# A change to a kernel

A Trainium2 kernel in raw Bass. Each change is traced through the code before it is run; then its result is given, and at the end why.

## The inputs

From the reference program:

~~~python
D_MODEL = 1024
BATCH = 1
SEQ = 256
DEPTH = 2
DEC_BATCH = 8
DEC_SEQ = 4
PAST_LEN = 1024
PAGE_SIZE = 128
N_A_LAYERS = DEPTH // 2
N_B_LAYERS = DEPTH - N_A_LAYERS
D_RNN = D_MODEL
LRU_HEADS = 8
LRU_BW = D_RNN // LRU_HEADS
CONV_W = 4
LRU_C = 8.0
N_HEADS = 16
QK_NOPE = 64
QK_ROPE = 32
V_HEAD = 64
KV_LORA = 256
Q_LORA = 512
ROPE_THETA = 10000.0
SOFTMAX_SCALE = (QK_NOPE + QK_ROPE) ** -0.5
Q_BLOCK = 128
PEER_HEADS = 8
PEER_KEYS = 128
PEER_EXPERTS = PEER_KEYS * PEER_KEYS
PEER_DK = 256
PEER_TOPK = 16
PEER_BLOCK = 256
RMS_EPS = 1e-6
NEG_INF = -1e30
kernel_name = 'yoco_rglru_mla_peer_step'
~~~

The reference program's inputs, by name, type and shape:

~~~text
x_prompt: float32 [1, 256, 1024]
x_sample: float32 [8, 4, 1024]
cache_ckv: float32 [80, 128, 256]
cache_krope: float32 [80, 128, 32]
page_table: int32 [8, 8]
state_h: float32 [8, 1, 1024]
state_conv: float32 [8, 1, 3, 1024]
ln_mix: float32 [2, 1024]
ln_ffn: float32 [2, 1024]
ln_final: float32 [1024]
lru_w_in: float32 [1, 1024, 2048]
lru_conv_w: float32 [1, 4, 1024]
lru_conv_b: float32 [1, 1024]
lru_gate_a_w: float32 [1, 8, 128, 128]
lru_gate_a_b: float32 [1, 1024]
lru_gate_x_w: float32 [1, 8, 128, 128]
lru_gate_x_b: float32 [1, 1024]
lru_lambda: float32 [1, 1024]
lru_w_out: float32 [1, 1024, 1024]
kv_norm: float32 [1024]
w_dkv: float32 [1024, 256]
ckv_norm: float32 [256]
w_kr: float32 [1024, 32]
w_uk: float32 [256, 16, 64]
w_uv: float32 [256, 16, 64]
mla_w_dq: float32 [1, 1024, 512]
mla_q_norm: float32 [1, 512]
mla_w_uq: float32 [1, 512, 1536]
mla_w_o: float32 [1, 1024, 1024]
peer_w_q: float32 [2, 1024, 2048]
peer_subkeys: float32 [2, 8, 2, 128, 128]
peer_u: float32 [2, 16384, 1024]
peer_v: float32 [2, 16384, 1024]
~~~

## The kernel

This version passes the check below. Parts that the changes do not touch are left out, as marked.

~~~python
from contextlib import ExitStack
import numpy as np
import concourse.bass as bass
from concourse import mybir
F32 = mybir.dt.float32
F32R = mybir.dt.float32r
U32 = mybir.dt.uint32
I32 = mybir.dt.int32
ALU = mybir.AluOpType
ACT = mybir.ActivationFunctionType
AX_X = mybir.AxisListType.X
P = 128
D = 1024
DC = D // P
SEQ, DB, DS = 256, 8, 4
NSAMP = DB * DS
TOK = SEQ + NSAMP
PAST, PAGE = 1024, 128
NPAGES = PAST // PAGE
NPOOL = 80
CONV = 4
HIST = CONV - 1
HEADS, NOPE, ROPE, VH = 16, 64, 32, 64
LAT, QLORA = 256, 512
LC, QC = LAT // P, QLORA // P
SCALE = float(NOPE + ROPE) ** -0.5
PH, KEYS, TOPK = 8, 128, 16
EPS = 1e-6
NEG = -1e30
LOWEST = -3.0e38
BLOCKS = [(0, 128), (128, 128), (256, NSAMP)]
NG = SEQ // 4
FIRST_G = P - 4 - NG
LATE = P - FIRST_G
EXPERTS = KEYS * KEYS
SLOT_STEPS = PH * TOPK // 4
ROW_BUFS = 4
SLOTS_ALL = 2 * P + SLOT_STEPS
SLOTS = 4
TILE = 1024
HALF = TILE // 2
PHASES = [("w_x", 8), ("w_gate", 8), ("w_out", 8), ("wq0", 16), ("u0", 128), ("v0", 128),
          ("kv", 4), ("w_dq", 4), ("w_uq", 8), ("w_o", 8), ("wq1", 16), ("u1", 128), ("v1", 128)]
FIRST = {}
NTILES = 0
# ... lines 46 to 48 left out
COUNT = dict(PHASES)
SPLIT = {}
# ... lines 51 to 53 left out
        SPLIT[_name] = _n
        _n += 2 * _k
QROWS = 16 + P
XBW = HIST + SEQ + DB * (HIST + DS)
SCW = SEQ + DB * (1 + DS)
G_MIX0, G_FFN0, G_MIX1, G_FFN1, G_FIN, G_KV, G_CKV, G_Q = 0, 8, 16, 24, 32, 40, 48, 50
NGAIN = 54
C_W, C_B, C_GA, C_GX, C_LAM = 0, 32, 40, 48, 56
NLRU = 64
class Steps:
    def __init__(self, eng, sem):
        self.eng, self.sem, self.n = eng, sem, 0
    def __call__(self, ins):
        self.n += 1
        ins.then_inc(self.sem, 1)
        self.eng.wait_ge(self.sem, self.n)
def build(nc, a, o):
    with ExitStack() as ctx:
        BASE = (nc.sbuf_base + 63) // 64 * 64
        HBW = P * SEQ
        NX = HBW
        R0 = NX + 4 * TILE
        RAW = R0 + 4608
        HL = RAW + SLOTS * TILE
        KON = HL + 4 * TILE
        def at(name, word, shape, dt=F32):
            return nc.alloc_sbuf_tensor_at(name, shape, dt, offset=BASE + 4 * word)
        def sem(name):
            return ctx.enter_context(nc.semaphore(name))
        raw = [at(f"raw{s}", RAW + s * TILE, [P, TILE]) for s in range(SLOTS)]
        hi = [at(f"hi{s}", HL + s * TILE, [P, HALF], F32R) for s in range(4)]
        lo = [at(f"lo{s}", HL + s * TILE + HALF, [P, HALF], F32R) for s in range(4)]
        X = at("X", KON, [P, DC, TOK])
        E = at("E", KON + 2304, [P, SLOTS_ALL])
        CM = at("CM", KON + 2592, [P, SLOTS_ALL])
        SE = at("SE", KON + 3072, [P, SLOT_STEPS], U32)
        SG = at("SG", KON + 3104, [P, SLOT_STEPS])
        SA = at("SA", KON + 3136, [P, SLOT_STEPS])
# ... lines 92 to 96 left out
        SQ = at("SQ", HL, [P, DC, TOK])
        ones = at("ones", HL + 2304, [P, P])
        RT = at("RT", HL + 2432, [P, TOK])
        RV = at("RV", HL + 2720, [P, TOK])
        SQF = at("SQF", NX, [P, DC, TOK])
        onesF = at("onesF", NX + 2304, [P, P])
        RTF = at("RTF", NX + 2432, [P, TOK])
        RVF = at("RVF", NX + 2720, [P, TOK])
        XN = at("XN", 25600, [P, DC, TOK])
        XB = at("XB", 0, [P, DC, XBW])
        XC = at("XC", 2560, [P, DC, TOK])
        GATE = at("GATE", 4864, [P, DC, TOK])
        RG = at("RG", 7168, [P, DC, TOK])
        IG = at("IG", 9536, [P, DC, TOK])
        LA = at("LA", 11840, [P, DC, SCW])
        LB = at("LB", 14208, [P, DC, SCW])
        LH = at("LH", 16576, [P, DC, SCW])
        Y = at("Y", 18944, [P, DC, TOK])
# ... lines 115 to 120 left out
        SP = at("SP", 28224, [P, 10, DC])
        HS = at("HS", 28352, [P, DC, 1 + DB])
        CV = at("CV", 28480, [P, DC, (1 + DB) * HIST])
        HB = at("HB", 0, [P, P, SEQ])
        XR = at("XR", NX, [P, D])
        ACC = at("ACC", NX, [P, D])
        XREP = at("XREP", NX + D, [P, DC * P])
        rows = [at(f"rows{b}", w, [P, D]) for b, w in enumerate((NX + D, NX + 2 * D, R0 + 2 * D, R0 + 3 * D))]
        XH = at("XH", R0, [P, DC, TOK], F32R)
        XL = at("XL", R0 + 2304, [P, DC, TOK], F32R)
        XGH = at("XGH", 0, [P, DC, TOK], F32R)
        XGL = at("XGL", 2304, [P, DC, TOK], F32R)
        XP = at("XP", 15328, [P, DC, TOK])
        QT = at("QT", 17632, [P, 2 * PH, TOK])
        SK = at("SK", 22240, [P, 2 * PH, KEYS])
        FREE_Q = 15328 // SEQ
        S = at("S", 24288, [P, 36, KEYS])
        FREE_S = 24288 // SEQ
# ... lines 139 to 141 left out
        CAND = at("CAND", W0 + 768, [P, PH, TOPK, TOPK])
        CS = at("CS", W0 + 2816, [P, PH, TOPK])
        CP = at("CP", W0 + 2944, [P, PH, TOPK], U32)
        CA = at("CA", W0 + 3072, [P, 2, PH * TOPK], U32)
        CF = at("CF", W0 + 3328, [P, 2, PH * TOPK])
        EE = at("EE", W0 + 3584, [P, 2, PH * TOPK])
        ZS = at("ZS", W0, [P, SLOTS_ALL // TOPK])
        assert W0 + 3840 <= HBW
        IT = at("IT", KON + 2304, [P, SEQ])
        JT = at("JT", KON + 2560, [P, SEQ])
        GT = at("GT", KON + 2816, [P, SEQ])
        EU = at("EU", NX + D, [P, SEQ], U32)
        IU = at("IU", NX + D + SEQ, [P, SEQ], U32)
        JU = at("JU", NX + D + 2 * SEQ, [P, SEQ], U32)
        ohi = [at(f"ohi{b}", NX + D + 512 * b, [P, 4, P]) for b in range(2)]
        ohj = [at(f"ohj{b}", NX + 2 * D + 512 * b, [P, 4, P]) for b in range(2)]
        WH = [at(f"WH{b}", NX + 3 * D + SEQ * b, [P, SEQ], F32R) for b in range(2)]
        WL = [at(f"WL{b}", NX + 3 * D + 2 * SEQ + SEQ * b, [P, SEQ], F32R) for b in range(2)]
        YT = at("YT", R0, [P, 2, D])
        PAGEW = 2 * LAT + PAGE
        pg = [at(f"pg{x}", x * NPAGES * PAGEW, [P, NPAGES, PAGEW]) for x in range(4)]
        M0 = 4 * NPAGES * PAGEW
        XM = at("XM", M0, [P, DC, TOK])
        AO = at("AO", M0, [P, DC, TOK])
        CT = at("CT", M0 + 2304, [P, LC, TOK])
        KR = at("KR", M0 + 2880, [P, TOK])
        KT = at("KT", M0 + 3168, [P, TOK])
        CN = at("CN", M0 + 3168, [NSAMP, LAT])
        M1 = M0 + 3456
        CQ = at("CQ", M1, [P, QC, TOK])
        CQN = at("CQN", M1 + 1152, [P, QC, TOK])
        CR = at("CR", M1 + 1152, [P, LC, TOK])
        QLS = at("QLS", M1, [P, LC, DB, HEADS * DS])
        QR = at("QR", M0, [ROPE, 2, HEADS, NSAMP])
        M2 = M1 + 2304
        QN = at("QN", M2, [P, HEADS // 2, TOK])
        QRC = at("QRC", M2 + 2304, [P, HEADS // 2, TOK])
        OL = at("OL", M1 + 1024, [P, LC, HEADS, NSAMP])
# ... lines 180 to 183 left out
        PS = [at(f"PS{b}", M3 + 1056 * b, [P, PAST + NSAMP]) for b in range(2)]
        PTS = at("PTS", M3 + 2112, [P, NPAGES + 1, P])
        OS = at("OS", M3 + 3264, [P, LAT])
        QRP = at("QRP", M3 + 3520, [ROPE, DB, HEADS * DS])
        M4 = M3 + 6144
        XNK = at("XNK", M4, [P, DC, TOK])
        KN = at("KN", M4, [P, HEADS // 2, SEQ])
        VV = at("VV", M4 + 2048, [P, 2, HEADS * VH])
# ... lines 192 to 196 left out
        PP = [at(f"PP{b}", HL + 512 * b, [P, 512]) for b in range(4)]
        PT = [at(f"PT{b}", HL + 2048 + 512 * b, [P, 512]) for b in range(4)]
        COS = at("COS", KON + 2304, [P, TOK])
        SIN = at("SIN", KON + 2592, [P, TOK])
        QROT = at("QROT", KON + 2880, [P, TOK])
        causal = at("causal", M4 + 4352, [P, P])
        ps = [ctx.enter_context(nc.psum_tensor(f"ps{b}", [P, 512], F32)) for b in range(8)]
        ips = ps[5][:, 0:P]
        VP = ps[4][:, 0:PH * TOPK]
        FP = ps[4][:, PH * TOPK:3 * PH * TOPK]
# ... lines 207 to 223 left out
        hi_ready, lo_ready, mm_done, h_evac = map(sem, ("hi_ready", "lo_ready", "mm_done", "h_evac"))
# ... lines 225 to 230 left out
        oh_ready, g_done, g_used, h_late, one_ready = map(sem, (
            "oh_ready", "g_done", "g_used", "h_late", "one_ready"))
        kr_ready, ct_ready, cnt_done, cn_ready, qr_ready, qr_in = map(sem, (
            "kr_ready", "ct_ready", "cnt_done", "cn_ready", "qr_ready", "qr_in"))
        sc_done, nm_ready, p_exp, p_ready, pt_done, pt_ready, pv_done, ol_ready = map(sem, (
            "sc_done", "nm_ready", "p_exp", "p_ready", "pt_done", "pt_ready", "pv_done", "ol_ready"))
        gate_ready = sem("gate_ready")
        k_done, k_evac, vv_done, vv_evac, ao_ready, ot_done = map(sem, (
            "k_done", "k_evac", "vv_done", "vv_evac", "ao_ready", "ot_done"))
        y_fin, qs_ready, kv_free = sem("y_fin"), sem("qs_ready"), sem("kv_free")
        PLAIN, EVAC = {}, {}
        n = 0
        for name, k in [("w_x", 8), ("gates", 16), ("w_gate", 8), ("w_out", 8), ("kv", 4), ("w_dq", 4),
                        ("w_uq", 8), ("q_lat", 4), ("v_up", 1), ("w_o", 8)]:
# ... lines 245 to 247 left out
        def last_use(phase, k):
            if phase in SPLIT:
                return lo_ready, SPLIT[phase] + 2 * k + 2
            return proj_done, PLAIN[phase] + k + 1
# ... lines 252 to 255 left out
            def load(t, s):
                src = a["stream"][t] if isinstance(t, int) else \
                    a["stream"][bass.ds(t, 1)].rearrange("a p f -> (a p) f")
                sp.dma_start(raw[s][:], src).then_inc(raw_full[s], 16)
# ... lines 260 to 262 left out
                def load_pages(b):
                    numbers = [sp.value_load(pages[0:1, n:n + 1], min_val=0, max_val=NPOOL - 1)
                               for n in range(b * NPAGES, (b + 1) * NPAGES)]
                    x = b % 4
                    if b >= 4:
                        sp.wait_ge(pv_done, (b - 4) // 2 + 1)
                    for j, number in enumerate(numbers):
                        page = a["pool"][bass.ds(number, 1)].rearrange("a p f -> (a p) f")
                        sp.dma_start(pg[x][:, j, :], page).then_inc(page_in[x], 16)
# ... lines 272 to 297 left out
        def _(pe):
            def full(phase, i, s):
                pe.wait_ge(raw_full[s], i * 16 + 16 * (FIRST[phase] // SLOTS + 1))
            def norm_chunk(k, c):
                if c == 0:
                    pe.wait_ge(ones_ready, k + 1)
                pe.wait_ge(sq_ready, N_BEFORE[k] + c + 1)
                last = c == N_CHUNKS[k] - 1
                one, sq = (onesF, SQF) if k in FFN_NORMS else (ones, SQ)
                mm = pe.matmul(ps[7][:, 0:TOK], one[:], sq[:, c, :], start=c == 0, stop=last)
                if last:
                    mm.then_inc(ss_done, 1)
            def norm(k):
                for c in range(N_CHUNKS[k]):
                    norm_chunk(k, c)
            def add_and_norm(phase, xin, come, k):
                project(phase, xin, come=come, follow=lambda t: norm_chunk(k, t - 2) if t >= 2 else None)
                norm_chunk(k, DC - 2)
                norm_chunk(k, DC - 1)
# ... lines 317 to 336 left out
            def experts(l):
                def three_passes(i, s, phase, row, after_late=False):
                    xh, xl = (XGH, XGL) if phase[0] == "w" else (XH, XL)
                    if after_late:
                        pe.wait_ge(h_late, i * SLOTS + LATE * l + s - 3 - FIRST_G)
                    elif not isinstance(i, int) or row + s - 3 > 0:
                        pe.wait_ge(h_evac, i * SLOTS + row + s - 3)
                    for half in range(2):
                        k = 2 * s + half
                        pe.wait_ge(lo_ready, i * (2 * SLOTS) + SPLIT[phase] + k + 1)
                        for c in range(4 * half, 4 * half + 4):
                            if phase[0] == "w" and isinstance(i, int) and s == 0:
                                pe.wait_ge(xgl_ready, DC * l + c + 1)
                            w = slice((c % 4) * P, (c % 4 + 1) * P)
                            h, r = hi[k % 4][:, w], lo[k % 4][:, w]
                            n = TOK if phase[0] == "w" else SEQ
                            pe.matmul(ps[s][:, 0:n], h, xh[:, c, 0:n], start=c == 0, stop=False)
                            pe.matmul(ps[s][:, 0:n], h, xl[:, c, 0:n], start=False, stop=False)
                            mm = pe.matmul(ps[s][:, 0:n], r, xh[:, c, 0:n], start=False, stop=c == DC - 1)
                        mm.then_inc(mm_done, 1)
                wq = f"wq{l}"
                for s in range(SLOTS):
                    three_passes(0, s, wq, QROWS * l)
                with pe.Fori(1, COUNT[wq] // SLOTS) as i:
                    for s in range(SLOTS):
                        three_passes(i, s, wq, QROWS * l)
                pe.wait_ge(h_evac, QROWS * l + 16)
                pe.wait_ge(sk_in, 16 * (l + 1))
                def bank(unit):
                    k = S_UNITS * l + unit
                    if k >= 4:
                        pe.wait_ge(s_evac, k - 3)
                    return ps[4 + k % 4]
# ... lines 370 to 391 left out
                u = f"u{l}"
                def u_tiles(i0, i1):
                    with pe.Fori(i0, i1) as i:
                        for s in range(SLOTS):
                            three_passes(i, s, u, QROWS * l + 16)
# ... lines 397 to 400 left out
                pe.wait_ge(gates_done, l + 1)
                for bk, src in ((6, E), (7, CM)):
                    for nb in range(2):
                        mm = pe.transpose(ps[bk][:, nb * P:(nb + 1) * P], src[:, nb * P:(nb + 1) * P], ident[:])
                    mm.then_inc(tr_done, 1)
                u_tiles(AT_TURN, FIRST_G // SLOTS)
                def g_batch(i, s):
                    b = (i - FIRST_G // SLOTS) * SLOTS + s
                    pe.wait_ge(oh_ready, b + NG * l + 1)
                    if not isinstance(i, int) or s >= 2:
                        pe.wait_ge(g_used, b + NG * l - 1)
                    for t in range(4):
                        mm = pe.matmul(gbank[s % 2][:, t * P:(t + 1) * P], ohi[s % 2][:, t, :], ohj[s % 2][:, t, :],
                                       start=True, stop=True)
                    mm.then_inc(g_done, 1)
                for s in range(SLOTS):
                    three_passes(FIRST_G // SLOTS, s, u, QROWS * l + 16)
                    g_batch(FIRST_G // SLOTS, s)
                with pe.Fori(FIRST_G // SLOTS + 1, P // SLOTS - 1) as i:
                    for s in range(SLOTS):
                        three_passes(i, s, u, QROWS * l + 16, True)
                        g_batch(i, s)
                for s in range(SLOTS):
                    three_passes(P // SLOTS - 1, s, u, QROWS * l + 16, True)
                def v_tile(i, s, first, last):
                    for half in range(2):
                        k = 2 * s + half
                        if first:
                            pe.wait_ge(g_used, NG * (l + 1))
                        pe.wait_ge(lo_ready, i * (2 * SLOTS) + SPLIT[f"v{l}"] + k + 1)
                        for nb in range(2):
                            t = slice(nb * P, (nb + 1) * P)
                            for n, (w, x) in enumerate(((WH, hi), (WL, hi), (WH, lo))):
                                mm = pe.matmul(ps[4 + 2 * half + nb][:], w[s % 2][:, t], x[k % 4][:],
                                               start=first and n == 0, stop=last and n == 2, skip_group_check=True)
                        mm.then_inc(mm_done, 1)
                for s in range(SLOTS):
                    v_tile(0, s, s == 0, False)
# ... lines 439 to 505 left out
            for t in range(8):
                i, s = divmod(t, SLOTS)
                full("w_uq", i, s)
                pe.wait_ge(proj_evac, EVAC["w_uq"] + (t - 3 if t < 4 else 4))
                if t < 4:
                    pe.wait_ge(vv_evac, t + 1)
# ... lines 512 to 540 left out
            def d_turn(d):
                for par in range(2):
                    pe.wait_ge(p_ready, of_duo(d, par))
                    if d >= 1:
                        pe.wait_ge(pt_ready, of_duo(d - 1, par))
                    for k in range(4):
                        mm = pe.transpose(ps[4 + par][:, k * P:(k + 1) * P],
                                          PP[2 * (d % 2) + par][:, k * P:(k + 1) * P], ident[:])
                    mm.then_inc(pt_done, 1)
# ... lines 550 to 571 left out
                def queries(b):
                    return [QLS[:, c, b, :] for c in range(LC)] + [QRP[:, b, :]]
# ... lines 574 to 588 left out
            def s_turn(j):
                bk = 3 * (j % 2)
                pe.wait_ge(p_ready, of_pair(j, 2))
                to = bk if j else 6
                for n in range(NPAGES):
                    pe.transpose(ps[to + n // 4][:, (n % 4) * P:(n % 4 + 1) * P], PS[j % 2][:, n * P:(n + 1) * P], ident[:])
                pe.transpose(ps[bk + 2][0:NSAMP, P:2 * P], PS[j % 2][:, PAST:PAST + NSAMP], ident[:]).then_inc(pt_done, 1)
# ... lines 596 to 609 left out
            def s_back(j):
                pe.wait_ge(os_ready, j + 1)
                if j:
                    pe.wait_ge(ol_ready, j)
                for c in range(LC):
                    mm = pe.transpose(ps[7][:, c * P:(c + 1) * P], OS[:, c * P:(c + 1) * P], ident[:])
                mm.then_inc(ot_done, 1)
# ... lines 617 to 659 left out
        def _(act):
            link = Steps(act, act_step)
            def square(k, src, came, meanwhile=None, order=None):
                for c in range(N_CHUNKS[k]):
                    came(c)
                    act.activation(SQ[:, c, :], src[:, order[c] if order else c, :], ACT.Square)\
                        .then_inc(sq_ready, 1)
                if meanwhile:
                    meanwhile()
                act.wait_ge(ms_ready, k + 1)
                act.activation(RV[:], RV[:], ACT.Sqrt).then_inc(sqrt_ready, 1)
            def evacuate(phase, write):
                def tile(i, s):
                    act.wait_ge(proj_done, i * SLOTS + PLAIN[phase] + s + 1)
                    write(i * SLOTS + s, s).then_inc(proj_evac, 1)
                with act.Fori(0, COUNT[phase] // SLOTS) as i:
                    for s in range(SLOTS):
                        tile(i, s)
            def at_chunk(t, k):
                return t[:, bass.ds(k, 1), :].rearrange("p a n -> p (a n)")
            def experts(l):
                kn = (1, 5)[l]
                added = EVAC[("w_out", "w_o")[l]]
                def split(i, s, phase):
                    act.wait_ge(raw_full[s], i * 16 + 16 * (FIRST[phase] // SLOTS + 1))
                    for half in range(2):
                        k = 2 * s + half
                        if not (isinstance(i, int) and SPLIT[phase] + 2 * SLOTS * i + k - 3 <= 0):
                            act.wait_ge(mm_done, i * (2 * SLOTS) + SPLIT[phase] + k - 3)
                        act.activation(hi[k % 4][:], raw[s][:, half * HALF:(half + 1) * HALF], ACT.Copy)\
                            .then_inc(hi_ready, 1)
                wq = f"wq{l}"
                for c in range(DC):
                    act.wait_ge(proj_evac, added + c + 1)
                    act.activation(SQF[:, c, :], X[:, c, :], ACT.Square).then_inc(sq_ready, 1)
                    act.wait_ge(xg_ready, DC * l + c + 1)
                    act.activation(XGH[:, c, :], XP[:, c, :], ACT.Copy).then_inc(xgh_ready, 1)
                    if c == DC - 2:
                        split(0, 0, wq)
# ... lines 699 to 704 left out
                for t in range(SLOTS, COUNT[wq]):
                    split(t // SLOTS, t % SLOTS, wq)
                    if t - SLOTS < DC:
                        c = t - SLOTS
                        act.wait_ge(xn_ready, (XN_FFN0, XN_FFN1)[l] + c + 1)
                        act.activation(XH[:, c, :], XP[:, c, :], ACT.Copy).then_inc(xh_ready, 1)
                def gelu(i, s):
                    act.activation(at_chunk(HB, i * SLOTS + s), ps[s % SLOTS][:, 0:SEQ], ACT.Gelu_apprx_tanh)\
                        .then_inc(h_evac, 1)
                def h_tile(i, s):
                    split(i, s, f"u{l}")
                    if not (isinstance(i, int) and SLOTS * i + s < 2):
                        gelu(i, s - 2)
                h_tile(0, 0)
                h_tile(0, 1)
                for unit in range(S_UNITS):
                    k = S_UNITS * l + unit
                    act.wait_ge(s_done, k + 1)
                    if unit in (1, 2):
                        act.activation(XR[:, (unit - 1) * 512:unit * 512], ps[4 + k % 4][:], ACT.Copy).then_inc(s_evac, 1)
                    else:
                        dst = 32 if unit == 0 else 4 * (unit - 3)
                        act.activation(S[:, dst:dst + 4, :], ps[4 + k % 4][:].rearrange("p (q k) -> p q k", q=4),
                                       ACT.Copy).then_inc(s_evac, 1)
                h_tile(0, 2)
                h_tile(0, 3)
                def h_tiles(i0, i1):
                    with act.Fori(i0, i1) as i:
                        for s in range(SLOTS):
                            h_tile(i, s)
                h_tiles(1, AT_EXP)
                act.wait_ge(topk_done, 3 * (l + 1))
                act.activation(CM[:], CM[:], ACT.Exp).then_inc(ex_ready, 1)
                h_tiles(AT_EXP, FIRST_G // SLOTS)
                def late_gelu(i, s):
                    t = ps[s % SLOTS][:, 0:SEQ]
                    act.activation(t, t, ACT.Gelu_apprx_tanh).then_inc(h_evac, 1)
                def late_tile(i, s):
                    split(i, s, f"u{l}")
                    late_gelu(i, s - 2)
                h_tile(FIRST_G // SLOTS, 0)
                h_tile(FIRST_G // SLOTS, 1)
                for s in (2, 3):
                    late_tile(FIRST_G // SLOTS, s)
                with act.Fori(FIRST_G // SLOTS + 1, P // SLOTS) as i:
                    for s in range(SLOTS):
                        late_tile(i, s)
                def v_tile(i, s):
                    if not (isinstance(i, int) and i == 0 and s < 2):
                        act.wait_ge(mm_done, i * (2 * SLOTS) + SPLIT[f"v{l}"] + 2 * s - 2)
                    act.activation(WH[s % 2][:], at_chunk(HB, i * SLOTS + s), ACT.Copy)
                    split(i, s, f"v{l}")
                def v_tiles(i0, i1):
                    with act.Fori(i0, i1) as i:
                        for s in range(SLOTS):
                            v_tile(i, s)
                act.wait_ge(g_used, NG * (l + 1))
                for s in range(2):
                    v_tile(0, s)
                    act.wait_ge(mm_done, SPLIT[f"u{l}"] + 2 * (P - 2 + s + 1))
                    late_gelu(P // SLOTS - 1, s + 2)
                v_tile(0, 2)
                v_tile(0, 3)
                act.wait_ge(h_late, LATE * (l + 1))
                v_tiles(1, SA_TILE // SLOTS)
                act.wait_ge(row_used, 2 * SLOT_STEPS * l + SLOT_STEPS)
                act.activation(SA[:], SA[:], ACT.Gelu_apprx_tanh).then_inc(act_done, 1)
                v_tiles(SA_TILE // SLOTS, P // SLOTS)
                act.wait_ge(mm_done, SPLIT[f"v{l}"] + 2 * P)
                for half in (1, 0):
                    act.activation(YT[:, 0, half * 512:(half + 1) * 512], ps[4 + 2 * half][:], ACT.Copy).then_inc(yt_act, 1)
            for t, name in ((gains, "gains"), (ident, "ident"), (sel, "sel"), (iota, "iota")):
                act.dma_start(t[:], a[name]).then_inc(const_in, 16)
# ... lines 778 to 800 left out
            def gate_inputs(*chunks):
                for c in chunks:
                    act.wait_ge(proj_done, PLAIN["w_gate"] + c + 1)
                    act.activation(GATE[:, c, :], ps[c % SLOTS][:, 0:TOK], ACT.Copy).then_inc(proj_evac, 1)
            act.wait_ge(z_ready, 1)
            act.activation(LA[:, :, 0:SEQ], RG[:, :, 0:SEQ], ACT.Exp)
# ... lines 807 to 824 left out
            def load_mla():
                act.dma_start(pages[:], a["pages"]).then_inc(table_in, 16)
                for t, name in ((COS, "cos"), (SIN, "sin"), (QROT, "qrot"), (causal, "causal"), (wukn, "wukn"), (wuv, "wuv"),
                                (wuk, "wuk"), (smask, "smask")):
                    act.dma_start(t[:], a[name]).then_inc(mla_in, 16)
# ... lines 830 to 839 left out
            act.wait_ge(kr_ready, 1)
            act.activation(CN[:], ps[4][0:NSAMP, 0:LAT], ACT.Copy).then_inc(cn_ready, 1)
            square(4, CQ, lambda c: act.wait_ge(proj_evac, EVAC["w_dq"] + 4))
            act.wait_ge(ct_ready, 1)
            act.dma_start(o["ckv"], CT[:]).then_inc(out_dma, 16)
            act.dma_start(o["kr"], KR[0:ROPE, :]).then_inc(out_dma, 16)
            for t in range(HEADS // 2):
                act.wait_ge(k_done, t + 1)
                act.activation(KN[:, t, :], ps[5 + t % 2][:, 0:SEQ], ACT.Copy).then_inc(k_evac, 1)
            act.wait_ge(qr_ready, 1)
            for q in range(4):
# ... lines 851 to 853 left out
            for t in range(4):
                act.wait_ge(proj_done, PLAIN["w_uq"] + 4 + t + 1)
                act.activation(QN[:, 2 * t, :], ps[t][:, 0:TOK], ACT.Copy)
                act.activation(QN[:, 2 * t + 1, :], ps[4 + t][:, 0:TOK], ACT.Copy).then_inc(proj_evac, 1)
            for p in range(4):
                c, par = divmod(p, 2)
# ... lines 860 to 876 left out
            def d_turn(d):
                for par in range(2):
                    act.wait_ge(pt_done, of_duo(d, par))
                    if d >= 2:
                        act.wait_ge(pv_done, 2 + d - 1)
                    act.activation(PT[2 * (d % 2) + par][:], ps[4 + par][:], ACT.Copy).then_inc(pt_ready, 1)
            def s_exp(j):
                bk = 3 * (j % 2)
                act.wait_ge(nm_ready, of_pair(j, 1))
                st = sstat[:, j % 2]
                for k in range(2):
                    act.activation(PS[j % 2][:, 512 * k:512 * k + 512], ps[bk + k][:], ACT.Exp,
                                   bias=st[:, 1, 0:1], scale=SCALE, accum_out=st[:, 2, k:k + 1])
                act.activation(PS[j % 2][:, PAST:], PS[j % 2][:, PAST:], ACT.Exp, bias=st[:, 1, 0:1], scale=SCALE,
                               accum_out=st[:, 2, 2:3]).then_inc(p_exp, 1)
            def s_turn(j):
                act.wait_ge(pt_done, of_pair(j, 2))
                if j >= 1:
                    act.wait_ge(pv_done, of_pair(j - 1, 1))
                for k in range(2):
                    to = 3 * (j % 2) if j else 6
                    act.activation(PTS[:, 4 * k:4 * k + 4, :], ps[to + k][:].rearrange("p (j q) -> p j q", q=P), ACT.Copy)
                act.activation(PTS[0:NSAMP, NPAGES, :], ps[3 * (j % 2) + 2][0:NSAMP, P:2 * P], ACT.Copy).then_inc(pt_ready, 1)
            def s_out(j):
                act.wait_ge(pv_done, of_pair(j, 1))
                if j >= 1:
                    act.wait_ge(ot_done, j)
                act.activation(OS[:], ps[6][:, 0:LAT], ACT.Copy).then_inc(os_ready, 1)
            def s_back(j):
                act.wait_ge(ot_done, j + 1)
                for par in range(2):
                    n0 = DS * (2 * j + par)
                    ins = act.activation(OL[:, :, :, n0:n0 + DS], ps[7][:, 0:LC * P].rearrange(
                        "p (c b h t) -> p b c h t", c=LC, b=2, t=DS)[:, par], ACT.Copy)
                ins.then_inc(ol_ready, 1)
# ... lines 912 to 939 left out
        def _(dve):
            link = Steps(dve, dve_step)
            def ones_for(k):
                dve.memset((onesF if k in FFN_NORMS else ones)[:], 1.0).then_inc(ones_ready, 1)
            def inv_rms(k, width):
                rt, rv = (RTF, RVF) if k in FFN_NORMS else (RT, RV)
                dve.wait_ge(ss_done, k + 1)
                dve.tensor_scalar(rv[:], ps[7][:, 0:TOK], 1.0 / width, EPS, ALU.mult, ALU.add).then_inc(ms_ready, 1)
                dve.wait_ge(sqrt_ready, k + 1)
                link(dve.reciprocal(rt[:], rv[:]))
            def scaled(dst, src, gain, chunks, ready=None):
                for c in range(chunks):
                    ins = dve.scalar_tensor_tensor(dst[:, c, :], src[:, c, :], gains[:, gain + c:gain + c + 1], RT[:],
                                                   ALU.mult, ALU.mult)
                    if ready:
                        ins.then_inc(ready, 1)
                return ins
            def add_to_x(phase, l):
                def low(c):
                    dve.wait_ge(xgh_ready, DC * l + c + 1)
                    dve.tensor_tensor(XGL[:, c, :], XP[:, c, :], XGH[:, c, :].bitcast(F32), ALU.subtract)\
                        .then_inc(xgl_ready, 1)
                gain = (G_FFN0, G_FFN1)[l]
                for c in range(DC):
                    dve.wait_ge(proj_done, PLAIN[phase] + c + 1)
                    dve.tensor_tensor(X[:, c, :], X[:, c, :], ps[c % SLOTS][:, 0:TOK], ALU.add).then_inc(proj_evac, 1)
                    dve.wait_ge(proj_evac, EVAC[phase] + c + 1)
                    dve.tensor_scalar(XP[:, c, :], X[:, c, :], gains[:, gain + c:gain + c + 1], None, ALU.mult)\
# ... lines 968 to 971 left out
            def per_head(fn, count):
                for k in range(count):
                    ins = fn(k)
                link(ins)
            def topk(at, heads, slot, l):
# ... lines 977 to 1009 left out
                for t in range(2):
# ... lines 1011 to 1014 left out
                    link(dve.tensor_reduce(EE[:, t, 0:n], eq, AX_X, ALU.add))
                dve.tensor_tensor(E[:, slot:slot + n], EE[:, 0, 0:n], EE[:, 1, 0:n], ALU.add).then_inc(topk_done, 1)
            def experts(l):
                kn = (1, 5)[l]
# ... lines 1019 to 1023 left out
                for t in range(COUNT[f"wq{l}"]):
                    dve.wait_ge(mm_done, SPLIT[f"wq{l}"] + 2 * (t + 1))
                    dve.tensor_tensor(QT[:, t, :], ps[t % SLOTS][:, 0:TOK], RTF[:], ALU.mult).then_inc(h_evac, 1)
                    if 3 <= t < 3 + DC:
                        c = t - 3
# ... lines 1029 to 1033 left out
                dve.wait_ge(topk_done, 3 * l + 1)
                dve.tensor_scalar(SE[:], E[:, 2 * P:SLOTS_ALL], float(EXPERTS * l), None, ALU.add).then_inc(se_ready, 1)
                for nb in range(2):
                    dve.wait_ge(s_evac, S_UNITS * l + 3 + 4 * (nb + 1))
# ... lines 1038 to 1062 left out
                def oh_i(i, s):
                    b = (i - FIRST_G // SLOTS) * SLOTS + s
                    dve.tensor_tensor(ohi[s % 2][:], ips.unsqueeze(1).broadcast_to([P, 4, P]),
                                      IT[:, bass.ds(b * 4, 4)].unsqueeze(2).broadcast_to([P, 4, P]), ALU.is_equal)
                def oh_j(i, s, t):
                    b = (i - FIRST_G // SLOTS) * SLOTS + s
                    ins = dve.tensor_scalar(ohj[s % 2][:, t, :], ips, JT[:, bass.ds(b * 4 + t, 1)],
                                            GT[:, bass.ds(b * 4 + t, 1)], ALU.is_equal, ALU.mult)
                    if t == 3:
                        ins.then_inc(oh_ready, 1)
                def apply(i, s):
                    b = (i - FIRST_G // SLOTS) * SLOTS + s
                    dve.wait_ge(g_done, b + NG * l + 1)
                    if not (isinstance(i, int) and i <= FIRST_G // SLOTS) or s >= 2:
                        dve.wait_ge(h_late, b + LATE * l - 1)
                    w = HB[:, :, bass.ds(b * 4, 4)]
                    dve.tensor_tensor(w, w, gbank[s % 2][:].rearrange("p (n j) -> p j n", n=4), ALU.mult)\
                        .then_inc(g_used, 1)
                def late_mult(i, s):
                    b = (i - FIRST_G // SLOTS) * SLOTS + s
                    dve.wait_ge(h_evac, i * SLOTS + QROWS * l + 16 + s + 1)
                    if isinstance(i, int) and i == P // SLOTS - 1 and s >= -1:
                        dve.wait_ge(g_used, NG * (l + 1))
                    else:
                        dve.wait_ge(g_used, b + NG * l + 2)
                    h = HB[:, bass.ds(i * SLOTS + s, 1), :].rearrange("p a n -> p (a n)")
                    dve.tensor_tensor(h, ps[s % SLOTS][:, 0:SEQ], h, ALU.mult).then_inc(h_late, 1)
                def g_slot(i, s):
                    first = isinstance(i, int) and i == FIRST_G // SLOTS
                    final = isinstance(i, int) and i == P // SLOTS - 2 and s == 3
                    if not first or s >= 1:
                        apply(i, s - 1)
                    if not final:
                        oh_i(i, s + 1)
                        oh_j(i, s + 1, 0)
                        oh_j(i, s + 1, 1)
                    if not first or s >= 2:
                        late_mult(i, s - 2)
                    if not final:
                        oh_j(i, s + 1, 2)
                        oh_j(i, s + 1, 3)
                oh_i(FIRST_G // SLOTS, 0)
                for t in range(4):
                    oh_j(FIRST_G // SLOTS, 0, t)
                dve.wait_ge(h_evac, QROWS * l + 16 + FIRST_G)
                for s in range(SLOTS):
                    g_slot(FIRST_G // SLOTS, s)
                with dve.Fori(FIRST_G // SLOTS + 1, P // SLOTS - 2) as i:
                    for s in range(SLOTS):
                        g_slot(i, s)
                for s in range(SLOTS):
                    g_slot(P // SLOTS - 2, s)
                last = P // SLOTS - 1
                apply(last, -1)
                for s in range(-2, 2):
                    late_mult(last, s)
                def v_rest(i, s):
                    for half in range(2):
                        k = 2 * s + half
                        dve.wait_ge(hi_ready, i * (2 * SLOTS) + SPLIT[f"v{l}"] + k + 1)
                        if half == 0:
                            hbr = HB[:, bass.ds(i * SLOTS + s, 1), :].rearrange("p a n -> p (a n)")
                            dve.tensor_tensor(WL[s % 2][:], hbr, WH[s % 2][:].bitcast(F32), ALU.subtract)
                        dve.tensor_tensor(lo[k % 4][:], raw[s][:, half * HALF:(half + 1) * HALF],
                                          hi[k % 4][:].bitcast(F32), ALU.subtract).then_inc(lo_ready, 1)
                def row(n):
                    b, k = n % ROW_BUFS, n % SLOT_STEPS
# ... lines 1130 to 1138 left out
                    else:
                        dve.wait_ge(row_used, 2 * SLOT_STEPS * l + n)
                        dve.scalar_tensor_tensor(ACC[:], rows[b][:], SA[:, k:k + 1], ACC[:], ALU.mult, ALU.add)\
                            .then_inc(row_used, 1)
                dve.wait_ge(lo_ready, SPLIT[f"v{l}"])
                rows_at = [ROW_TILE + (SA_TILE - 5 - ROW_TILE) * n // SLOT_STEPS for n in range(SLOT_STEPS)]
                rows_at += [SA_TILE + 2 + (P - 7 - SA_TILE) * n // SLOT_STEPS for n in range(SLOT_STEPS)]
                for t in range(P):
# ... lines 1147 to 1149 left out
                    for n in range(2 * SLOT_STEPS):
                        if rows_at[n] == t:
                            row(n)
                dve.wait_ge(mm_done, SPLIT[f"v{l}"] + 2 * COUNT[f"v{l}"])
                for half in (1, 0):
                    dve.tensor_copy(YT[:, 1, half * 512:(half + 1) * 512], ps[5 + 2 * half][:]).then_inc(yt_dve, 1)
                ones_for((2, 6)[l])
                for k, c in enumerate(CHUNK_ORDER):
                    dve.wait_ge(y_turned, DC * l + k + 1)
                    dve.tensor_tensor(X[:, c, :], X[:, c, :], ps[CHUNK_BANK[k]][:, 0:TOK], ALU.add).then_inc(x_ready, 1)
                dve.wait_ge(x_ready, DC * (l + 1))
            ones_for(0)
# ... lines 1162 to 1166 left out
            dve.wait_ge(sp_act, 1)
            dve.tensor_scalar(SP[:, 2, :], SP[:, 1, :], 1.0, None, ALU.add).then_inc(sp_dve, 1)
            dve.wait_ge(sp_dve, 1)
            link(dve.tensor_scalar(SP[:, 4, :], SP[:, 2, :], -1.0, None, ALU.add))
# ... lines 1171 to 1180 left out
            def taps(k, c):
                return ((XC[:, c, 0:SEQ], XB[:, c, k:k + SEQ]),
                        (XC[:, c, SEQ:TOK].rearrange("p (b t) -> p b t", b=DB),
                         XB[:, c, HIST + SEQ:XBW].rearrange("p (b t) -> p b t", b=DB)[:, :, k:k + DS]))
# ... lines 1185 to 1206 left out
            def sample_cols(t, off):
                return t[:, :, SEQ:SCW].rearrange("p c (b t) -> p c b t", b=DB)[:, :, :, off:]
            def samples(t):
                return t[:, :, SEQ:TOK].rearrange("p c (b t) -> p c b t", b=DB)
# ... lines 1211 to 1237 left out
            link(dve.tensor_tensor(KT[:], ps[3][:, 0:TOK], SIN[:], ALU.mult))
            dve.tensor_tensor(KR[:], KR[:], KT[:], ALU.add).then_inc(kr_ready, 1)
            dve.wait_ge(act_step, 2)
            dve.wait_ge(xn_ready, XN_MIX1 + DC)
# ... lines 1242 to 1278 left out
            def d_norm(d):
                qb, ns, heads = duo(d)
                kk = P * (qb + 1)
                st = stat[:, d % 2]
                for par in range(2):
                    pp = PP[2 * (d % 2) + par][:].rearrange("p (i k) -> p i k", k=kk)
                    dve.wait_ge(p_exp, of_duo(d, par))
                    link(dve.reciprocal(st[:, 3, 4 * par:4 * par + ns], st[:, 2, 4 * par:4 * par + ns]))
                    dve.tensor_tensor(pp, pp, st[:, 3, 4 * par:4 * par + ns].unsqueeze(2).broadcast_to([P, ns, kk]),
                                      ALU.mult).then_inc(p_ready, 1)
            def d_out(d):
                qb, ns, heads = duo(d)
                dve.wait_ge(pv_done, 2 + d + 1)
                k = heads[0][0] // 2
                dve.tensor_copy(AO[:, k:k + ns, qb * P:(qb + 1) * P],
                                ps[6 + d % 2][:, 0:ns * P].rearrange("p (i q) -> p i q", i=ns)).then_inc(ao_ready, 1)
# ... lines 1295 to 1307 left out
            def s_norm(j):
                st = sstat[:, j % 2]
                p = PS[j % 2]
                dve.wait_ge(p_exp, of_pair(j, 2))
                link(dve.tensor_reduce(st[:, 3, 0:1], st[:, 2, 0:3], AX_X, ALU.add))
                link(dve.reciprocal(st[:, 3, 1:2], st[:, 3, 0:1]))
                dve.tensor_scalar(p[:], p[:], st[:, 3, 1:2], None, ALU.mult).then_inc(p_ready, 1)
# ... lines 1315 to 1357 left out
                def low_part(i, k):
                    half = slice((k % 2) * HALF, (k % 2 + 1) * HALF)
                    pool.wait_ge(hi_ready, i * (2 * SLOTS) + SPLIT[f"wq{l}"] + k + 1)
                    pool.tensor_tensor(lo[k % 4][:], raw[k // 2][:, half], hi[k % 4][:].bitcast(F32), ALU.subtract)\
                        .then_inc(lo_ready, 1)
                def low_parts(i0, i1):
                    with pool.Fori(i0, i1) as i:
                        for k in range(2 * SLOTS):
                            low_part(i, k)
                def fetch(n):
                    b, k = n % ROW_BUFS, n % SLOT_STEPS
                    if n >= ROW_BUFS:
                        pool.wait_ge(row_used, 2 * SLOT_STEPS * l + n - ROW_BUFS + 1)
                    table = a["u_rows" if n < SLOT_STEPS else "v_rows"]
                    pool.indirect_dma_start(rows[b][:], None, table[:],
                                            bass.IndirectOffsetOnAxis(ap=SE[:, k:k + 1], axis=0)).then_inc(row_in[b], 16)
# ... lines 1374 to 1385 left out
MLA_LOADS = 8
DUOS = 6
def of_duo(d, par):
    return 2 + 2 * d + par + 1
def of_pair(j, each):
    return j + 1 if j < 2 else each * DUOS + j + 1
def duo(d):
    qb, ns, first = (1, 2, 4 * d) if d < 4 else (0, 4, 8 * (d - 4))
    return qb, ns, [[first + 2 * i + par for i in range(ns)] for par in range(2)]
AT_EXP = 12
AT_TURN = 13
ROW_TILE = 3
SA_TILE = 60
S_UNITS = 11
CHUNK_ORDER = (4, 5, 6, 7, 0, 1, 2, 3)
CHUNK_BANK = (0, 1, 2, 3, 4, 5, 6, 0)
FFN_NORMS = (1, 5)
N_CHUNKS = [8, 8, 8, LC, QC, 8, 8]
N_BEFORE = [sum(N_CHUNKS[:k]) for k in range(7)]
XN_MIX0, XN_FFN0, XN_KV, XN_MIX1, XN_Q, XN_FFN1 = 0, 8, 16, 24, 32, 36
def shape_constants():
    f = np.float32
    half = ROPE // 2
    inv = np.power(f(10000.0), -np.arange(half, dtype=f) / f(half)).astype(f)
    pos = np.concatenate([np.arange(SEQ), np.tile(PAST + np.arange(DS), DB)]).astype(f)
    ang = inv[:, None] * pos[None, :]
    cos = np.tile(np.cos(ang), (P // half, 1)).astype(f)
    sin = np.tile(np.concatenate([-np.sin(ang), np.sin(ang)]), (P // ROPE, 1)).astype(f)
    q, k = np.arange(P)[:, None], np.arange(P)[None, :]
    causal = np.where(k <= q, 0.0, NEG).astype(f)
    t = np.tile(np.arange(DS), 2 * HEADS)[:, None, None]
# ... lines 1417 to 1420 left out
    return {"cos": cos, "sin": sin, "qrot": qrot, "causal": causal, "smask": smask, "ident": np.eye(P, dtype=f),
            "sel": np.tile(np.eye(NSAMP, dtype=f), (P // NSAMP, 1)), "iota": np.tile(np.arange(P, dtype=f), (P, 1))}
def kernel(**inputs):
# ... lines 1424 to 1427 left out
    def cols(v):
        return v.reshape(-1, P).T
    def tiles(w):
        k, m = w.shape
        return w.reshape(k // P, P, m // P, P).transpose(2, 1, 0, 3).reshape(m // P, P, k)
    def features(a3):
        return a3.reshape(a3.shape[0], -1, P).transpose(2, 1, 0)
    stream = np.zeros((NTILES, P, TILE), f)
    def put(phase, t):
        stream[FIRST[phase]:FIRST[phase] + len(t), :, :t.shape[2]] = t
# ... lines 1438 to 1449 left out
    for s, w in ((2, x["w_kr"]), (3, x["w_kr"][:, swap])):
        stream[FIRST["kv"] + s] = np.tile(w.reshape(DC, P, ROPE), (1, 1, P // ROPE)).transpose(1, 0, 2).reshape(P, -1)
# ... lines 1452 to 1486 left out
    a = {k: nc.dram_tensor(f"in_{k}", v.shape, mybir.dt.from_np(v.dtype), kind="ExternalInput").ap()
         for k, v in arrays.items()}
    o = {k: nc.dram_tensor(f"out_{k}", s, F32, kind="ExternalOutput").ap() for k, s in outs.items()}
    build(nc, a, o)
    r = _run(nc, [{f"in_{k}": v for k, v in arrays.items()}], core_ids=[0]).results[0]
    def tokens(t):
        return t.transpose(2, 1, 0).reshape(t.shape[2], -1)
# ... lines 1494 to 1501 left out
~~~

## The check

Each version is built for the chip and then run in the instruction-level simulator with its race detector on. The run must end, and the outputs must be finite and agree with the reference within bounds. A version can fail by a data race, a semaphore race, a deadlock, NaN or inf, wrong values, a read of memory that it has not written, or a refusal by the build. The simulator fills memory that was never written with NaN and refuses most reads of bytes that still belong to an earlier tile.

## Change 1, to the kernel above

~~~diff
--- before.py
+++ after.py
@@ -126,8 +126,8 @@
         ACC = at("ACC", NX, [P, D])
         XREP = at("XREP", NX + D, [P, DC * P])
         rows = [at(f"rows{b}", w, [P, D]) for b, w in enumerate((NX + D, NX + 2 * D, R0 + 2 * D, R0 + 3 * D))]
-        XH = at("XH", R0, [P, DC, TOK], F32R)
-        XL = at("XL", R0 + 2304, [P, DC, TOK], F32R)
+        XHL = at("XHL", R0, [P, 2, DC, TOK], F32R)
+        XH, XL = XHL[:, 0], XHL[:, 1]
         XGH = at("XGH", 0, [P, DC, TOK], F32R)
         XGL = at("XGL", 2304, [P, DC, TOK], F32R)
         XP = at("XP", 15328, [P, DC, TOK])
@@ -349,7 +349,13 @@
                                 pe.wait_ge(xgl_ready, DC * l + c + 1)
                             w = slice((c % 4) * P, (c % 4 + 1) * P)
                             h, r = hi[k % 4][:, w], lo[k % 4][:, w]
-                            n = TOK if phase[0] == "w" else SEQ
+                            if phase[0] == "u":
+                                out = ps[s][:, 0:SEQ]
+                                pe.matmul(out, r, XH[:, c, 0:SEQ], start=c == 0, stop=False)
+                                mm = pe.matmul(out.unsqueeze(1).broadcast_to([P, 2, SEQ]), h, XHL[:, :, c, 0:SEQ],
+                                               start=False, stop=c == DC - 1)
+                                continue
+                            n = TOK
                             pe.matmul(ps[s][:, 0:n], h, xh[:, c, 0:n], start=c == 0, stop=False)
                             pe.matmul(ps[s][:, 0:n], h, xl[:, c, 0:n], start=False, stop=False)
                             mm = pe.matmul(ps[s][:, 0:n], r, xh[:, c, 0:n], start=False, stop=c == DC - 1)
~~~

### Trace

1. The diff, hunk by hunk.
 - Hunk 1: `XH` and `XL` (R0 and R0+2304) become views `XHL[:, 0]`, `XHL[:, 1]` of one tensor `[P, 2, DC, TOK]` at R0.
 - Hunk 2: in `three_passes`, phase "u" issues two matmuls per chunk: `r` by XH over 256 columns, then `h` by `XHL[:, :, c, 0:SEQ]` over 2×256 columns, with an output that repeats `ps[s][:, 0:SEQ]`. The other phases keep three matmuls, with n = TOK.

2. Addresses. DC*TOK = 8*288 = 2304 words. `XHL[:, 0]` starts at R0 and `XHL[:, 1]` at R0+2304, the old addresses. The total is 4608 words and `RAW = R0 + 4608`, so it ends exactly where raw starts. No byte moves and no space is added.

3. Does each later use still index properly? `act.activation(XH[:, c, :], XP[:, c, :], ACT.Copy)` indexes a `[P, DC, TOK]` view, dtype F32R as before. The kernel already indexes access patterns after reshaping. The XL writer is in the omitted part of `experts`; its view has the same shape.

4. Which phases take the branch? `three_passes` is called with "wq0/1" and "u0/1". "w" falls through with n = 288, as before, on XGH/XGL. "u" used n = 256 and now branches. The `continue` skips only the rest of one c; `mm` holds the broadcast matmul of c = 3 or c = 7, so `mm.then_inc(mm_done, 1)` still fires once per half. Per tile that is 2 increments, and 256 for 128 tiles, as before.

5. Operand readiness. The new first matmul reads `lo`. Before it stands `pe.wait_ge(lo_ready, i * 8 + SPLIT[phase] + k + 1)`. For i=0, s=0, half=0 that is SPLIT+1; for i=13, s=2, half=1 it is SPLIT+104+6. In the last trip, i=31, s=3, half=1, it is SPLIT+256. `lo` is raw minus hi, hence hi is complete too. XH and XL waits before the u phase are in omitted lines; both tensors were read by the first chunk of the old code, so a wait placed ahead of `u_tiles` covers the new order equally.

6. Does release move? The act split waits `mm_done` before overwriting `hi[k % 4]`. MATMULs complete in program order per the Trainium skill's TensorE page, so the final broadcast matmul's increment also covers the earlier `r` matmul.

7. Shapes for half 0, c = 0: stationary `[128, 128]` F32R; moving `[128, 2, 256]`, steps 2304 and 1, 512 elements; output `[128, 2, 256]`, steps 0 and 1. The moving limit is 512 and the output is 512 columns inside one 2 KiB bank, touching only bytes 0..1023. Partition remains dim 0, so the later steps stay inside it. Both matrix dtypes are F32R.

8. Accumulation flags. At c = 0 the `r` matmul has start=True: it clears the bank's bits, overwrites columns 0..255 and sets them. The broadcast matmul has start=False everywhere, so no second clear occurs. At c = 3 stop is False, at c = 4 start is False, and c = 7 closes the group. Moving the starting matmul to `r` is consistent.

9. Can one instruction add twice to one element? Column j first receives h·XH[j], and 256 elements later h·XL[j]. The Trainium skill's PSUM page describes a flags-0 matmul as adding each current output element where the bit is set. Read element by element, the sum is r·XH + h·XH + h·XL, the old three terms. The DMA warning about repeated destinations concerns DMA writes, not PSUM accumulation. For a repeated PSUM column within a matmul the Trainium skill does not say explicitly. If the additions were taken against one old value, one term would vanish and H would be far wrong; this remains the exposed point.

10. Bank neighbours. Act's late gelu writes `ps[s]` in place and DVE's `late_mult` reads it. PE waits `h_evac` or `h_late` before touching ps[s], ahead of the first new matmul. The g banks and the v banks 4..7 are not touched by the branch. Rounding order changes at c level only, fp32 additions of the same terms.

11. Weighing. Addresses, counts, waits, flags and limits close. The riskiest access is the zero-step PSUM output, supported by element-wise accumulation with the bits set by the preceding `start=c == 0` matmul. Forecast: passes, with wrong values as the main alternative and a refusal of the repeated output next.

Verdict before the run: it passes the check (chance of passing: 62 in 100).

### Result

The version was refused by the build.

~~~text
AssertionError: Matmult output 0 (ps0): the access pattern [[512, 128], [0, 2], [1, 256]] ([step, count] pairs, steps in elements) names some elements more than once. No semaphore wait can go between two writes of one instruction, and bass does not define which of them stays (an accumulating DMA loses additions). Name each element once, or split the instruction into several, each waiting for the one before to complete.
  line 297, in build: @block.tensor
  line 476, in _: experts(0)
  line 405, in experts: three_passes(0, s, u, QROWS * l + 16)
  line 355, in three_passes: mm = pe.matmul(out.unsqueeze(1).broadcast_to([P, 2, SEQ]), h, XHL[:, :, c, 0:SEQ],
~~~

## Why change 1 failed

Another version passed the same check. Against the failing version (the hunks that bear on the fault; 6 others are left out):

~~~diff
--- before.py
+++ after.py
@@ -349,13 +352,7 @@
                                 pe.wait_ge(xgl_ready, DC * l + c + 1)
                             w = slice((c % 4) * P, (c % 4 + 1) * P)
                             h, r = hi[k % 4][:, w], lo[k % 4][:, w]
-                            if phase[0] == "u":
-                                out = ps[s][:, 0:SEQ]
-                                pe.matmul(out, r, XH[:, c, 0:SEQ], start=c == 0, stop=False)
-                                mm = pe.matmul(out.unsqueeze(1).broadcast_to([P, 2, SEQ]), h, XHL[:, :, c, 0:SEQ],
-                                               start=False, stop=c == DC - 1)
-                                continue
-                            n = TOK
+                            n = TOK if phase[0] == "w" else SEQ
                             pe.matmul(ps[s][:, 0:n], h, xh[:, c, 0:n], start=c == 0, stop=False)
                             pe.matmul(ps[s][:, 0:n], h, xl[:, c, 0:n], start=False, stop=False)
                             mm = pe.matmul(ps[s][:, 0:n], r, xh[:, c, 0:n], start=False, stop=c == DC - 1)
@@ -410,6 +407,22 @@
                         mm = pe.transpose(ps[bk][:, nb * P:(nb + 1) * P], src[:, nb * P:(nb + 1) * P], ident[:])
                     mm.then_inc(tr_done, 1)
                 u_tiles(AT_TURN, FIRST_G // SLOTS)
+                def two_part(i, s, after_late=True):
+                    if after_late:
+                        pe.wait_ge(h_late, i * SLOTS + LATE * l + s - 3 - FIRST_G)
+                    else:
+                        pe.wait_ge(h_evac, i * SLOTS + QROWS * l + 16 + s - 3)
+                    both = ps[s][:].rearrange("p (a n) -> p a n", a=2)
+                    for half in range(2):
+                        k = 2 * s + half
+                        pe.wait_ge(lo_ready, i * (2 * SLOTS) + SPLIT[u] + k + 1)
+                        for c in range(4 * half, 4 * half + 4):
+                            w = slice((c % 4) * P, (c % 4 + 1) * P)
+                            pe.matmul(both, hi[k % 4][:, w], XHL[:, :, c, 0:SEQ],
+                                      start=c == 0, stop=c == DC - 1, skip_group_check=True)
+                            mm = pe.matmul(ps[s][:, 0:SEQ], lo[k % 4][:, w], XHL[:, 0, c, 0:SEQ],
+                                           start=False, stop=c == DC - 1, skip_group_check=True)
+                        mm.then_inc(mm_done, 1)
                 def g_batch(i, s):
                     b = (i - FIRST_G // SLOTS) * SLOTS + s
                     pe.wait_ge(oh_ready, b + NG * l + 1)
@@ -745,16 +760,30 @@
                 def late_gelu(i, s):
                     t = ps[s % SLOTS][:, 0:SEQ]
                     act.activation(t, t, ACT.Gelu_apprx_tanh).then_inc(h_evac, 1)
+                def low_x(i, s, first=False):
+                    n = i * SLOTS + s - FIRST_G + TWO_PART * l
+                    if not first:
+                        act.wait_ge(h_summed, n - 1)
+                    act.activation(LOWX[s % 2][:], ps[s % SLOTS][:, SEQ:], ACT.Copy).then_inc(lowx_ready, 1)
+                def summed_gelu(i, s):
+                    act.wait_ge(h_summed, i * SLOTS + s - FIRST_G + TWO_PART * l + 1)
+                    late_gelu(i, s)
                 def late_tile(i, s):
                     split(i, s, f"u{l}")
-                    late_gelu(i, s - 2)
-                h_tile(FIRST_G // SLOTS, 0)
-                h_tile(FIRST_G // SLOTS, 1)
-                for s in (2, 3):
-                    late_tile(FIRST_G // SLOTS, s)
-                with act.Fori(FIRST_G // SLOTS + 1, P // SLOTS) as i:
+                    low_x(i, s - 2)
+                    summed_gelu(i, s - 3)
+                i0 = FIRST_G // SLOTS
+                h_tile(i0, 0)
+                h_tile(i0, 1)
+                split(i0, 2, f"u{l}")
+                low_x(i0, 0, True)
+                split(i0, 3, f"u{l}")
+                low_x(i0, 1, True)
+                summed_gelu(i0, 0)
+                with act.Fori(i0 + 1, P // SLOTS) as i:
                     for s in range(SLOTS):
                         late_tile(i, s)
+                summed_gelu(P // SLOTS - 1, 1)
                 def v_tile(i, s):
                     if not (isinstance(i, int) and i == 0 and s < 2):
                         act.wait_ge(mm_done, i * (2 * SLOTS) + SPLIT[f"v{l}"] + 2 * s - 2)
@@ -1093,6 +1122,10 @@
                         dve.wait_ge(g_used, b + NG * l + 2)
                     h = HB[:, bass.ds(i * SLOTS + s, 1), :].rearrange("p a n -> p (a n)")
                     dve.tensor_tensor(h, ps[s % SLOTS][:, 0:SEQ], h, ALU.mult).then_inc(h_late, 1)
+                def sum_parts(i, s):
+                    dve.wait_ge(lowx_ready, i * SLOTS + s - FIRST_G + TWO_PART * l + 1)
+                    t = ps[s % SLOTS][:, 0:SEQ]
+                    dve.tensor_tensor(t, t, LOWX[s % 2][:], ALU.add).then_inc(h_summed, 1)
                 def g_slot(i, s):
                     first = isinstance(i, int) and i == FIRST_G // SLOTS
                     final = isinstance(i, int) and i == P // SLOTS - 2 and s == 3
~~~

The cause is the output operand `out.unsqueeze(1).broadcast_to([P, 2, SEQ])`, with `out = ps[s][:, 0:SEQ]`. Its access pattern is `[[512, 128], [0, 2], [1, 256]]`. The middle pair has step 0 and count 2, so one matmul names each of its 256 columns per partition twice: 512 writes for 256 elements. The change meant the PSUM to add `h·XH` and then `h·XL` into the same columns.

The rule that decides is the message's: an instruction's output must name each element once, because no semaphore wait can go between two writes of one instruction. The PSUM page gives accumulation per output element. The trace-back names the first "u" call, `three_passes(0, s, u, QROWS * l + 16)`, so the refusal comes while the program is built, before anything runs.

The repair restores three separate matmuls in `three_passes`. In `two_part` the doubled moving operand stays, but `both = ps[s][:].rearrange("p (a n) -> p a n", a=2)` names 512 distinct columns of the bank. ScalarE copies the upper half in `low_x`, and `sum_parts` adds it to the lower half. This cures the fault: the second sum is now made by a separate, ordered instruction.

On a chip. The build refuses this version, so no program exists and nothing reaches a chip.

The trace in hindsight. Step 9 went wrong. It asked "Can one instruction add twice to one element?" and answered from the PSUM page's per-element description, although it then noted that the skill "does not say explicitly" for a repeated column. It set aside the DMA page's repeated-destination rule as one about DMA writes only. The message applies the same objection to a matmul output.

Step 7 wrote down the pattern, "steps 0 and 1", and tested only size, bank, partition and dtypes. It never asked whether a destination may repeat an element, and step 11 then counted "limits" as closed. The printed code showed the novelty: `broadcast_to` appears elsewhere on inputs, such as `ips.unsqueeze(1).broadcast_to([P, 4, P])`, and on an output only in the changed line.

Step 10's "at c level only" holds if it means within each chunk: the chunks keep their order, and inside each one the `r` product now comes first; that is a matter of rounding. The arithmetic in steps 2, 4 and 5 recounts correctly.

To carry over. When a change gives a matmul a broadcast or zero-step output so that one instruction accumulates twice, count the elements that the output pattern names against the distinct ones. If they differ, expect the build to refuse it, however PSUM accumulates between instructions.
